# A change to a kernel

A Trainium2 kernel in Tile. Each change is traced through the code before it is run; then its result is given, and at the end why.

## The reference

~~~python
import numpy as np
def setup_inputs():
    B, S, D = 8, 2048, 2048
    return {
        "x": np.random.randn(B, S, D).astype(np.float32),
        "w": np.random.randn(D, D).astype(np.float32),
    }
def reference(x, w):
    cs = np.cumsum(x, axis=1)
    diff = cs - np.concatenate([np.zeros((cs.shape[0], 1, cs.shape[2]), dtype=np.float32), cs[:, :-1, :]], axis=1)
    return np.matmul(diff, w).astype(np.float32)
import numpy as _np_drawn
_drawn = setup_inputs
def setup_inputs():
    _np_drawn.random.seed(236103818)
    return _drawn()
~~~

## The kernel

This version passes the check below.

~~~python
from contextlib import ExitStack
import concourse.bass as bass
import concourse.tile as tile
from concourse import bass_isa, bass_utils, mybir
from concourse._compat import with_exitstack
from concourse.bass import ds, ts
@with_exitstack
def kernel_body(
    ctx: ExitStack,
    tc: tile.TileContext,
    x: bass.AP,
    w: bass.AP,
    out: bass.AP,
):
    nc = tc.nc
    P = 128
    B, S, D = x.shape
    M = B * S
    K = D
    N = D
    KO = K // P
    KH = KO // 2
    NH = N // 2
    NB = 512
    f16 = mybir.dt.float16
    bf16 = mybir.dt.bfloat16
    f32 = mybir.dt.float32
    ADD = mybir.AluOpType.add
    SUB = mybir.AluOpType.subtract
    MUL = mybir.AluOpType.mult
    MAX = mybir.AluOpType.max
    AX = mybir.AxisListType
    COPY = mybir.ActivationFunctionType.Copy
    ABS = mybir.ActivationFunctionType.Abs
    TOP = 2048.0
    ROW = 4000.0
    TINY = 1e-34
    WARM = 11
    PLAIN = 4
    EARLY = 2
    KQ = KO // 4
    LAST = 3
    END = M // P
    x2 = x.rearrange("b s d -> (b s) d")
    out2 = out.rearrange("b s d -> (b s) d")
    const = ctx.enter_context(tc.tile_pool(name="const", bufs=1))
    W_all = const.tile([P, KH, 4 * NH], f32, name="W")
    W = [W_all[:, k, :] for k in range(KH)]
    whole = [t.rearrange("p (a h n) -> p a h n", a=2, h=2) for t in W]
    pieces = [
        t.bitcast(f16).rearrange("p (i n j c) -> p i j n c", i=4, j=2, c=NB) for t in W
    ]
    B11, T1, B12, T2, B21, T3, B22, T4 = (
        [p[:, i // 2, i % 2] for p in pieces] for i in range(8)
    )
    blocks = W_all.bitcast(f16).rearrange(
        "p k (i n j c) -> p i j k n c", i=4, j=2, c=NB
    )
    def quarter_of(i, a, n):
        return blocks[:, i // 2, i % 2, ds(4 * a, 4), n, :]
    def spare_of(i, k):
        return blocks[:, i // 2, i % 2, ds(k, 2), :, :]
    uw = const.tile([P, 2], f32, name="uw")
    uinv = const.tile([P, 2], f32, name="uinv")
    waste = const.tile([P, NH], mybir.dt.uint8, name="waste")
    F = const.tile([P, 5, NH], f32, name="F")
    turned_x = [
        [const.tile([P, KH, P], f16, name=f"x{i}{j}") for j in range(2)] for i in range(4)
    ]
    numbers = ctx.enter_context(tc.tile_pool(name="numbers", bufs=16))
    psum = ctx.enter_context(tc.tile_pool(name="ps", bufs=1, space=bass.MemoryType.PSUM))
    def bank(i):
        return psum.tile([P, NB], f32, name=f"b{i}")
    last = {}
    def after(engine, ask):
        if engine in last:
            with tc.issue_after(last[engine].ins):
                said = ask()
        else:
            said = ask()
        last[engine] = said[-1] if isinstance(said, tuple) else said
        return said
    where = {}
    queue_of_x = [PLAIN, PLAIN + 2, PLAIN + 3]
    for t in range(PLAIN + 4, END, 4):
        queue_of_x += [t, t + 2, t + 1, t + 3]
    for i, t in enumerate(queue_of_x):
        where[t] = [F[:, i % 3, :], F[:, 3 + i % 2, :]]
    unit = {}
    sums_of = {}
    scales = {}
    sizes = {}
    def load(t, i):
        if t < END:
            after(
                "sp",
                lambda: nc.sync.dma_start(
                    where[t][i], x2[ds(t * P, P), ds(i * NH, NH)]
                ),
            )
    def weigh(t, sides=range(2)):
        if t < END:
            if t not in sums_of:
                sums_of[t] = numbers.tile([P, 8], f32, name="of")
            for i in sides:
                after(
                    "act",
                    lambda: nc.scalar.activation(
                        waste,
                        where[t][i],
                        ABS,
                        scale=1.0 / ROW,
                        accum_out=sums_of[t][:, i : i + 1],
                    ),
                )
    def scale_of(t):
        if t < END:
            m2 = sums_of.pop(t)
            m, s = (m2[:, i : i + 1] for i in (2, 3))
            u = m2[:, 4:6]
            scales[t], unit[t] = s, u
            after(
                "dve",
                lambda: nc.vector.tensor_scalar(m, m2[:, :1], m2[:, 1:2], TINY, ADD, MAX),
            )
            after("dve", lambda: nc.vector.reciprocal(s, m))
            sizes[t] = m
    def unit_of(t):
        if t < END:
            u, m = unit[t], sizes.pop(t)
            after("pool", lambda: nc.gpsimd.tensor_scalar(u, uw, m, None, MUL))
    def units(t):
        return [unit[t][:, h : h + 1] for h in range(2)]
    def narrowed(t):
        return where[t][0].bitcast(f16)
    def narrow(t, sides=range(2)):
        if t < END:
            s = scales[t]
            for i in sides:
                after(
                    "act",
                    lambda: nc.scalar.activation(
                        narrowed(t)[:, ds(i * NH, NH)], where[t][i], COPY, scale=s
                    ),
                )
    def place(t):
        return turned_x[(t - PLAIN) // 2 % 2 + 2 * (t % 2)]
    def turn(t, halves=range(2)):
        if t < END:
            for i in halves:
                after(
                    "sp",
                    lambda: nc.sync.dma_start_transpose(
                        place(t)[i], narrowed(t)[:, ds(i * NH, NH)]
                    ),
                )
    def alone(shape, dtype, name, until=ctx):
        pool = until.enter_context(tc.tile_pool(name=f"{name}_", bufs=1))
        return pool.tile(shape, dtype, name=name)
    with ExitStack() as head:
        ring = [alone([P, NH], bf16, f"wb{i}", head) for i in range(7)]
        results = [alone([P, NB], f32, f"o{i}", head) for i in range(5)]
        first = head.enter_context(tc.tile_pool(name="first", bufs=1))
        def turn_of(tiles):
            tiles.append(tiles.pop(0))
            return tiles[-1]
        xP = first.tile([P, PLAIN, KO, P], bf16, name="xP")
        eye = first.tile([P, P], bf16, name="eye")
        wsum = first.tile([P, 2, KO], f32, name="wsum")
        wtop = first.tile([P, 2], f32, name="wtop")
        zeros = F[:, 4, : NB // 2].bitcast(bf16)
        def resting(k, a):
            return whole[k][:, a, 1, :]
        number = [resting(i, 1)[:, :P] for i in range(3)]
        nc.vector.memset(zeros, 0.0)
        nc.vector.memset(number[0], 1.0)
        nc.vector.tensor_tensor_scan(
            number[1], number[0], number[0], 0.0, MUL, ADD
        )
        nc.vector.transpose(number[2], number[1])
        for i in range(0, P, 32):
            own = ds(i, 32)
            nc.vector.tensor_scalar(
                eye[own, :],
                number[1][own, :],
                number[2][own, i : i + 1],
                None,
                mybir.AluOpType.is_equal,
            )
        def load_x(q, rows=range(PLAIN)):
            for r in rows:
                nc.sync.dma_start(
                    resting(KH - 1 - q, r // 2)[:, ds(r % 2 * NB, NB)],
                    x2[ds(r * P, P), ds(q * KQ * P, KQ * P)],
                )
        def cast_x(q, pairs=range(2)):
            xb = resting(q, 0).bitcast(bf16).rearrange("p (a c) -> p a c", a=2)
            for a in pairs:
                after(
                    "dve",
                    lambda: nc.vector.tensor_copy(xb[:, a], resting(KH - 1 - q, a)),
                )
            return xb
        def turn_x(xb, a, i):
            v = bank(i).bitcast(bf16)
            for k in range(2 * KQ):
                at = ds(k * P, P)
                after("pe", lambda: nc.tensor.transpose(v[:, at], xb[:, a, at], eye))
            return v
        def turned(q, a, v, engine):
            to = xP[:, ds(2 * a, 2), ds(q * KQ, KQ), :].rearrange("p r k m -> p r (k m)")
            v = v.rearrange("p (r c) -> p r c", r=2)
            if engine == "act":
                after("act", lambda: nc.scalar.copy(to, v))
            else:
                after("dve", lambda: nc.vector.tensor_copy(to, v))
        wb = {}
        def fetch(h, ko):
            wt = whole[ko % KH][:, ko // KH, h, :]
            nc.sync.dma_start(wt, w[ds(ko * P, P), ds(h * NH, NH)])
        def cast(h, ko):
            wt = whole[ko % KH][:, ko // KH, h, :]
            b = wb[h, ko] = turn_of(ring)
            if h == 0 and ko < EARLY:
                after("act", lambda: nc.scalar.copy(b, wt))
            else:
                after("dve", lambda: nc.vector.tensor_copy(b, wt))
        def measure(h, ko):
            wt = whole[ko % KH][:, ko // KH, h, :]
            after(
                "act",
                lambda: nc.scalar.activation(
                    waste,
                    wt,
                    ABS,
                    scale=1.0 / TOP,
                    accum_out=wsum[:, h, ko : ko + 1],
                ),
            )
        def taken(h, ko):
            cast(h, ko)
            measure(h, ko)
        def greatest_of_w(h):
            u, m = (t[:, h : h + 1] for t in (uw, wtop))
            after("dve", lambda: nc.vector.tensor_reduce(m, wsum[:, h], AX.X, MAX))
            nc.gpsimd.partition_all_reduce(u, m, P, bass_isa.ReduceOp.max)
        def scale_of_w(h):
            u, v = (t[:, h : h + 1] for t in (uw, uinv))
            after("dve", lambda: nc.vector.tensor_scalar(u, u, TINY, None, MAX))
            after("dve", lambda: nc.vector.reciprocal(v, u))
        def here(h, r):
            return range(1 if h == 0 and r == PLAIN - 1 else 2)
        def plain(h, r, ko):
            for n in here(h, r):
                after(
                    "pe",
                    lambda: nc.tensor.matmul(
                        ps[r][n],
                        xP[:, r, ko, :],
                        wb[h, ko][:, ds(n * NB, NB)],
                        start=(ko == 0),
                        stop=(ko == KO - 1),
                    ),
                )
        def put(c, rows, columns, queue=nc.gpsimd):
            return queue.dma_start(out2[rows, columns], c)
        spare = [
            t.rearrange("p k m -> p (k m)").bitcast(f32)
            for t in (turned_x[2][0], turned_x[2][1], turned_x[3][1])
        ]
        def plain_out(h, r):
            for n in here(h, r):
                if h == r == 0:
                    c = F[:, 2, ds(n * NB, NB)]
                elif h == 0:
                    c = turn_of(results)
                elif 2 * r + n not in (3, 4, 5):
                    c = turn_of(ring).bitcast(f32)
                else:
                    c = spare.pop(0)
                if (('act', 'dve'), ('act', 'dve'))[h][n] == "act":
                    after("act", lambda: nc.scalar.copy(c, ps[r][n]))
                else:
                    after("dve", lambda: nc.vector.tensor_copy(c, ps[r][n]))
                done.append((c, ds(r * P, P), ds(h * NH + n * NB, NB)))
        def block(dst, a, h, k, engine):
            src = whole[k][:, a, h, :].rearrange("p (n c) -> p n c", c=NB)
            if engine == "dve":
                after(
                    "dve", lambda: nc.vector.tensor_scalar(dst[k], src, uinv[:, h : h + 1], None, MUL)
                )
            else:
                after(
                    "act", lambda: nc.scalar.activation(dst[k], src, COPY, scale=uinv[:, h : h + 1])
                )
        def dummies(banks):
            for i in banks:
                after(
                    "pe",
                    lambda: nc.tensor.matmul(
                        bank(i), zeros[:, :P], zeros, start=True, stop=True
                    ),
                )
        dummies([i % 6 for i in range(WARM)])
        AHEAD = 1
        done = []
        ps = [[bank(2 * r + n) for n in here(0, r)] for r in range(PLAIN)]
        loads = {q * KQ: q for q in range(1, 4)}
        for ko in range(KO):
            if ko in loads:
                load_x(loads[ko])
            if ko < 2:
                load_x(0, range(2 * ko, 2 * ko + 2))
            fetch(0, ko)
        for a in range(2):
            xb = cast_x(0, [a])
            v = turn_x(xb, a, 6 + a)
            dummies([4 + i % 2 for i in range((5, 4)[a])])
            turned(0, a, v, "dve")
            if a == 0:
                for ko in range(EARLY):
                    cast(0, ko)
            for r in (2 * a, 2 * a + 1):
                plain(0, r, 0)
        measure(0, 0)
        for ko in range(1, KO - 1):
            if ko >= EARLY:
                cast(0, ko)
            measure(0, ko)
            q = (ko + 1) // KQ
            turning = ko % KQ == KQ - 1
            if turning:
                xb = cast_x(q)
            for r in range(PLAIN):
                if turning and r in (0, PLAIN - 1):
                    a = r // 2
                    turned(q, a, turn_x(xb, a, 7), "act")
                plain(0, r, ko)
        for ko in range(KO - 1, KO):
            cast(0, ko)
            measure(0, ko)
        for ko in range(AHEAD):
            fetch(1, ko)
            cast(1, ko)
        for r in range(PLAIN):
            for ko in range(KO - 1, KO):
                plain(0, r, ko)
            plain_out(0, r)
        greatest_of_w(0)
        for ko in range(AHEAD):
            measure(1, ko)
        ps = [[bank(2 * r + n) for n in here(1, r)] for r in range(PLAIN)]
        left = [(B, a, k) for a, B in enumerate((B11, B21)) for k in range(KH)]
        def turn_left(n):
            for _ in range(min(n, len(left))):
                B, a, k = left.pop(0)
                block(B, a, 0, k, "dve")
        def bring(ko):
            fetch(1, ko)
            cast(1, ko)
            measure(1, ko)
            if ko == AHEAD:
                scale_of_w(0)
            if ko > AHEAD:
                turn_left(1)
            if ko == 10:
                load(PLAIN, 0)
                load(PLAIN, 1)
                weigh(PLAIN)
                scale_of(PLAIN)
            if ko == 11:
                narrow(PLAIN)
        for ko in range(KO - LAST):
            if ko >= AHEAD:
                bring(ko)
            for r in range(PLAIN):
                plain(1, r, ko)
        for ko in range(KO - LAST, KO):
            bring(ko)
        load(PLAIN + 2, 0)
        load(PLAIN + 2, 1)
        for c, rows, columns in done[:4]:
            put(c, rows, columns, nc.sync)
        stored = done[4:]
        done = []
        greatest_of_w(1)
        scale_of_w(1)
        def finish_row(r):
            for ko in range(KO - LAST, KO):
                plain(1, r, ko)
            if r == 1:
                plain_out(1, 1)
                plain_out(1, 0)
                done[:] = done[2:] + done[:2]
            elif r:
                plain_out(1, r)
        def left_over(ps):
            for ko in range(KO):
                after(
                    "pe",
                    lambda: nc.tensor.matmul(
                        ps,
                        xP[:, PLAIN - 1, ko, :],
                        (B11, B21)[ko // KH][ko % KH][:, 1, :],
                        start=(ko == 0),
                        stop=(ko == KO - 1),
                    ),
                )
            c = turned_x[3][0].rearrange("p k m -> p (k m)").bitcast(f32)
            after("act", lambda: nc.scalar.activation(c, ps, COPY, scale=uw[:, :1]))
            rows = ds((PLAIN - 1) * P, P)
            after("sp", lambda: put(c, rows, ds(NB, NB), nc.sync))
        turn_left(KH)
        unit_of(PLAIN)
        turn(PLAIN)
        weigh(PLAIN + 2)
        finish_row(0)
        for k in range(KH):
            block(B12, 0, 1, k, "dve")
            if k == 1:
                scale_of(PLAIN + 2)
            if k % 2:
                if k // 2:
                    finish_row(k // 2)
        unit_of(PLAIN + 2)
        narrow(PLAIN + 2)
        there = xP.rearrange("p r k m -> p (r k m)")
        x5 = there[:, : 2 * K].bitcast(f32)
        where[PLAIN + 1] = [x5[:, :NH], x5[:, NH:]]
        after("sp", lambda: nc.sync.dma_start(x5, x2[ds((PLAIN + 1) * P, P), :]))
        def stores(which):
            for c, rows, columns in which:
                after("sp", lambda: put(c, rows, columns, nc.sync))
        stores(stored)
        stores(done[3:5])
        turn(PLAIN + 2)
        weigh(PLAIN + 1)
        scale_of(PLAIN + 1)
        unit_of(PLAIN + 1)
        narrow(PLAIN + 1)
        turn(PLAIN + 1)
        load(PLAIN + 3, 0)
        load(PLAIN + 3, 1)
        left_over(bank(2))
        stores(done[5:6] + done[:3] + done[6:])
        for k in range(KH):
            after("dve", lambda: nc.vector.tensor_tensor(T1[k], B12[k], B11[k], SUB))
    class Part:
        def __init__(self, ap):
            self.all = ap
        def __getitem__(self, k):
            return self.all[:, k // 4, ds(k % 4 * P, P)]
        def half(self, n):
            return Quarter(self.all[:, n, :])
    class Quarter:
        def __init__(self, ap):
            self.all = ap
        def __getitem__(self, k):
            return self.all[:, ds(k * P, P)]
    free = [alone([P, NB], f32, f"c{i}") for i in range(7)]
    free += free[:2]
    del free[:2]
    S1_all = alone([P, 4, NB], f16, "S1")
    S1 = [S1_all[:, ds(2 * i, 2), :] for i in range(2)]
    inner = alone([P, 20, NB], f16, "inner")
    flow = alone([P, 4, NB], f16, "flow")
    S1 = [Part(t) for t in S1]
    passing = [Quarter(inner[:, j, :]) for j in range(4)]
    def pair():
        return [one_c() for _ in range(2)]
    def one_c():
        return free.pop(0)
    class Inner:
        def __init__(self, i, *sums):
            self.t11, self.t12, self.t21, self.t22 = (
                quarter_of(i, a, n) for a in range(2) for n in range(2)
            )
            self.Q1, self.Q2, self.Q4 = sums
            self.Q3 = self.t12
        def first(self):
            less(self.Q1, self.t12, self.t11)
            less(self.Q2, self.t22, self.Q1)
        def second(self):
            less(self.Q2, self.t22, self.Q1)
        def fourth(self):
            less(self.Q4, self.t21, self.Q2)
        def third(self):
            less(self.t12, self.t22, self.t12)
        def weights(self):
            places = dict(
                p1=self.t11, p2=self.t21, p3=self.t22, p4=self.Q4,
                p5=self.Q1, p6=self.Q2, p7=self.Q3,
            )
            return {j: pieces_of(t) for j, t in places.items()}
    def in_twos(t):
        return t if len(t.shape) == 4 else t.rearrange("p (a b) n -> p a b n", b=2)
    def pieces_of(t):
        t = in_twos(t)
        return [t[:, a, b, :] for a in range(2) for b in range(2)]
    def half_of(t, i):
        return in_twos(t)[:, i]
    def lessen(dst, p, q):
        for k in range(len(dst)):
            after("dve", lambda: nc.vector.tensor_tensor(dst[k], p[k], q[k], SUB))
    def less(dst, p, q):
        if len(dst.shape) == 4 or len(p.shape) == 4 or len(q.shape) == 4:
            dst, p, q = in_twos(dst), in_twos(p), in_twos(q)
        after("dve", lambda: nc.vector.tensor_tensor(dst, p, q, SUB))
    def total(dst, p, q, op):
        after("dve", lambda: nc.vector.tensor_tensor(dst.all, p.all, q.all, op))
    def steps(to, a, b, first, pieces):
        for i in range(pieces):
            ks = range(i * KH // pieces, (i + 1) * KH // pieces)
            def some():
                for k in ks:
                    for n in range(2):
                        said = nc.tensor.matmul(
                            to[n],
                            a[k],
                            b[k][:, n, :],
                            start=(first and k == 0),
                            stop=(k == KH - 1),
                            skip_group_check=True,
                        )
                return said
            yield lambda: after("pe", some)
    def product(to, a, b, first):
        for some in steps(to, a, b, first, 4):
            some()
    def quarter(to, a, b, first):
        def some():
            for k in range(4):
                said = nc.tensor.matmul(
                    to, a[k], b[k], start=(first and k == 0), stop=(k == 3), skip_group_check=True
                )
            return said
        after("pe", some)
    def keep(c, p, u):
        after("act", lambda: nc.scalar.activation(c, p, COPY, scale=u))
    def add(c, p, u):
        after("dve", lambda: nc.vector.scalar_tensor_tensor(c, p, u, c, MUL, ADD))
    def keeps(c, p, u):
        for n in range(2):
            keep(c[n], p[n], u)
    def adds(c, p, u):
        for n in range(2):
            add(c[n], p[n], u)
    def put(c, t, at):
        after("sp", lambda: nc.sync.dma_start(out2[ds(t * P, P), ds(at * NB, NB)], c))
        free.append(c)
    store = put
    def puts(c, t, h):
        for n in range(2):
            put(c[n], t, 2 * h + n)
    def parts(t):
        return [Part(a.rearrange("p (n k) m -> p n (k m)", n=2)) for a in place(t)]
    def sums_in(a, b, to):
        a11, a12, a21, a22 = a.half(0), a.half(1), b.half(0), b.half(1)
        s1, s2, s3, s4 = to
        def one():
            total(s1, a21, a22, ADD)
            total(s2, s1, a11, SUB)
        def two():
            total(s3, a11, a21, SUB)
            total(s4, a12, s2, SUB)
        return one, two, (a11, a12, a22, s1, s2, s3, s4)
    in_2 = Inner(4, inner[:, 4:8, :], inner[:, 8:12, :], flow)
    in_3 = Inner(6, inner[:, 12:16, :], inner[:, 16:20, :], spare_of(2, 0))
    in_4 = Inner(7, spare_of(2, 2), spare_of(2, 4), flow)
    in_5 = Inner(1, spare_of(2, 6), quarter_of(6, 1, 0), flow)
    in_1 = Inner(0, spare_of(2, 6), S1_all, flow)
    def group_plain(g, X, Y, Z, V):
        h = g + 2
        lg, lh, kg = (units(t)[0] for t in (g, h, g + 1))
        ug, uh, vg = (units(t)[1] for t in (g, h, g + 1))
        A11g, A12g = parts(g)
        A11h, A12h = parts(h)
        A21g, A22g = parts(g + 1)
        A21h, A22h = parts(h + 1)
        S1g, S1h = S1
        S2g, S2h, S3g, S3h, S4g, S4h = A11g, A11h, A21g, A21h, A12g, A12h
        load(g + 4, 0)
        load(g + 4, 1)
        product(X, A11g, B11, True)
        for k in range(3):
            block(B22, 1, 1, k, "act")
        C11g = pair()
        keeps(C11g, X, lg)
        for k in range(3, 5):
            block(B22, 1, 1, k, "act")
        weigh(h + 1)
        for k in range(5, KH):
            block(B22, 1, 1, k, "dve")
        product(V, A12g, B21, True)
        product(Y, A11h, B11, True)
        lessen(T2[:1], B22[:1], T1[:1])
        adds(C11g, V, lg)
        total(S1g, A21g, A22g, ADD)
        total(S3g, A11g, A21g, SUB)
        total(S2g, S1g, A11g, SUB)
        lessen(T2[1:2], B22[1:2], T1[1:2])
        scale_of(h + 1)
        unit_of(h + 1)
        narrow(h + 1)
        kh, vh = units(h + 1)
        turn(h + 1)
        puts(C11g, g, 0)
        lessen(T2[2:], B22[2:], T1[2:])
        product(Z, A12h, B21, True)
        C11h, C22g = (
            [
                inner[:, ds(j, 2), :].rearrange("p a n -> p (a n)").bitcast(f32)
                for j in (i, i + 2)
            ]
            for i in (12, 16)
        )
        keeps(C11h, Y, lh)
        product(V, S1g, T1, True)
        keeps(C22g, V, vg)
        load(h + 4, 0)
        total(S4g, A12g, S2g, SUB)
        product(X, S2g, T2, False)
        C12g = pair()
        keeps(C12g, X, ug)
        lessen(T3, B22, B12)
        product(V, S4g, B22, False)
        total(S1h, A21h, A22h, ADD)
        total(S3h, A11h, A21h, SUB)
        total(S2h, S1h, A11h, SUB)
        weigh(g + 4)
        scale_of(g + 4)
        unit_of(g + 4)
        narrow(g + 4)
        load(h + 4, 1)
        turn(g + 4)
        load(g + 5, 0)
        load(g + 5, 1)
        product(X, S3g, T3, False)
        adds(C11h, Z, lh)
        puts(C11h, h, 0)
        del free[-2:]
        adds(C12g, V, ug)
        puts(C12g, g, 1)
        product(Y, S2h, T2, False)
        C12h = pair()
        keeps(C12h, Y, uh)
        adds(C22g, X, vg)
        puts(C22g, g + 1, 1)
        del free[-2:]
        total(S4h, A12h, S2h, SUB)
        product(Z, S1h, T1, True)
        weigh(h + 4)
        lessen(T4[:4], B21[:4], T2[:4])
        scale_of(h + 4)
        unit_of(h + 4)
        lessen(T4[4:], B21[4:], T2[4:])
        C22h = pair()
        keeps(C22h, Z, vh)
        narrow(h + 4)
        weigh(g + 5)
        product(Y, S3h, T3, False)
        in_2.first()
        in_2.fourth()
        load(h + 5, 0)
        load(h + 5, 1)
        turn(h + 4, [0])
        scale_of(g + 5)
        unit_of(g + 5)
        adds(C22h, Y, vh)
        puts(C22h, h + 1, 1)
        product(Z, S4h, B22, False)
        in_2.third()
        adds(C12h, Z, uh)
        puts(C12h, h, 1)
        narrow(g + 5)
        weigh(h + 5)
        turn(h + 4, [1])
        turn(g + 5, [0])
        product(X, A22g, T4, False)
        C21 = pair()
        keeps(C21, X, kg)
        turn(g + 5, [1])
        puts(C21, g + 1, 0)
        product(Y, A22h, T4, False)
        less(in_3.Q1, in_3.t12, in_3.t11)
        scale_of(h + 5)
        unit_of(h + 5)
        C21 = pair()
        keeps(C21, Y, kh)
        narrow(h + 5)
        in_3.second()
        less(in_1.Q1, in_1.t12, in_1.t11)
        turn(h + 5)
        load(g + 8, 0)
        load(g + 8, 1)
        puts(C21, h + 1, 0)
    def group_half(g, X, Y, q, e, v, w, now):
        h = g + 2
        A11g, A12g = parts(g)
        A11h, A12h = parts(h)
        A21g, A22g = parts(g + 1)
        A21h, A22h = parts(h + 1)
        S1g, S1h = S1
        S2g, S2h, S3g, S3h, S4g, S4h = A11g, A11h, A21g, A21h, A12g, A12h
        lg, lh = (units(t)[0] for t in (g, h))
        ug, uh, vg, vh = (units(t)[1] for t in (g, h, g + 1, h + 1))
        next_g, next_h, next_k, next_l = g + 4, h + 4, g + 5, h + 5
        P6g, P6h = steps(X, S2g, T2, False, 4), steps(Y, S2h, T2, False, 4)
        P7g, P7h = steps(X, S3g, T3, False, 8), steps(Y, S3h, T3, False, 4)
        def go(some, n=1):
            for _ in range(n):
                next(some)()
        def seven(A, Q, Cg, Ch, fill):
            Q = Q.weights()
            a11, a12, a22, s1, s2, s3, s4 = A
            go(fill, 2)
            quarter(q, a11, Q["p1"], True)
            add(Cg[0], q, ug)
            quarter(e, s1, Q["p5"], True)
            add(Ch[1], e, uh)
            quarter(v, a12, Q["p2"], True)
            add(Cg[0], v, ug)
            quarter(q, s2, Q["p6"], False)
            add(Cg[1], q, ug)
            quarter(e, s4, Q["p3"], False)
            add(Cg[1], e, ug)
            go(fill)
            quarter(q, s3, Q["p7"], False)
            add(Ch[1], q, uh)
            go(fill, 3)
            quarter(q, a22, Q["p4"], False)
            add(Ch[0], q, uh)
        one, two, A2 = sums_in(A12g, A12h, passing)
        product(X, A11g, B11, True)
        load(next_h, 0)
        load(next_h, 1)
        load(next_k, 0)
        one()
        two()
        in_3.fourth()
        less(in_4.Q1, in_4.t12, in_4.t11)
        C11g = pair()
        keeps(C11g, X, lg)
        product(Y, A11h, B11, True)
        C11h = pair()
        keeps(C11h, Y, lh)
        weigh(next_g)
        a11, a12, a22, s1, s2, s3, s4 = A2
        Q = in_2.weights()
        quarter(q, a11, Q["p1"], True)
        total(S1g, A21g, A22g, ADD)
        total(S3g, A11g, A21g, SUB)
        add(C11g[0], q, lg)
        quarter(e, s1, Q["p5"], True)
        add(C11h[1], e, lh)
        total(S2g, S1g, A11g, SUB)
        quarter(v, a12, Q["p2"], True)
        add(C11g[0], v, lg)
        put(C11g[0], g, 0)
        quarter(q, s2, Q["p6"], False)
        add(C11g[1], q, lg)
        quarter(e, s4, Q["p3"], False)
        add(C11g[1], e, lg)
        put(C11g[1], g, 1)
        total(S1h, A21h, A22h, ADD)
        total(S3h, A11h, A21h, SUB)
        total(S2h, S1h, A11h, SUB)
        go(P6g, 2)
        quarter(q, s3, Q["p7"], False)
        add(C11h[1], q, lh)
        put(C11h[1], h, 1)
        scale_of(next_g)
        unit_of(next_g)
        narrow(next_g)
        load(next_k, 1)
        total(S4g, A12g, S2g, SUB)
        in_1.third()
        go(P6g, 2)
        C12g = pair()
        keeps(C12g, X, ug)
        weigh(next_h)
        turn(next_g, [0])
        quarter(q, a22, Q["p4"], False)
        add(C11h[0], q, lh)
        put(C11h[0], h, 0)
        total(S4h, A12h, S2h, SUB)
        one, two, A3 = sums_in(
            S4g, S4h, (S2h.half(0), S2h.half(1), S4h.half(0), passing[2])
        )
        go(P6h, 4)
        C12h = pair()
        keeps(C12h, Y, uh)
        in_3.third()
        one()
        two()
        scale_of(next_h)
        unit_of(next_h)
        narrow(next_h)
        load(next_l, 1)
        weigh(next_k)
        seven(A3, in_3, C12g, C12h, P7g)
        turn(next_g, [1])
        turn(next_h, [0])
        scale_of(next_k)
        unit_of(next_k)
        narrow(next_k)
        less(in_5.Q2, in_5.t12, in_5.t11)
        less(in_5.Q2, in_5.t22, in_5.Q2)
        product((v, w), S1g, T1, True)
        adds(C12g, (v, w), ug)
        puts(C12g, g, 1)
        C22g = pair()
        keeps(C22g, (v, w), vg)
        load(next_l, 0)
        in_4.second()
        product((q, e), S1h, T1, True)
        adds(C12h, (q, e), uh)
        puts(C12h, h, 1)
        C22h = pair()
        keeps(C22h, (q, e), vh)
        go(P7g, 2)
        now("P4.s1")
        now("P4.s3")
        adds(C22g, X, vg)
        puts(C22g, g + 1, 1)
        now("P4.fp4")
        now("P4.s2")
        go(P7h, 4)
        in_4.third()
        adds(C22h, Y, vh)
        puts(C22h, h + 1, 1)
        now("P4.s4")
        less(in_1.Q2, in_1.t22, in_1.Q1)
    def fill_by(op, a, b):
        def some(to):
            x, y = (in_twos(t) for t in (a, b))
            after("dve", lambda: nc.vector.tensor_tensor(in_twos(to), x, y, op))
        return some
    sevens = {
        "P1": (in_1, {"p4": fill_by(SUB, quarter_of(0, 1, 0), S1_all)}),
        "P2": (in_2, {"p4": fill_by(SUB, quarter_of(4, 1, 0), inner[:, 8:12, :])}),
        "P3": (in_3, {"p2": fill_by(ADD, spare_of(2, 0), inner[:, 16:20, :])}),
        "P4": (in_4, {"p4": fill_by(SUB, quarter_of(7, 1, 0), spare_of(2, 4))}),
        "P5": (
            in_5,
            {
                "p4": fill_by(SUB, quarter_of(1, 1, 0), quarter_of(6, 1, 0)),
                "p5": fill_by(SUB, quarter_of(1, 1, 1), quarter_of(6, 1, 0)),
            },
        ),
    }
    open_banks = []
    scratch = list(passing)
    class Group:
        def __init__(self, g):
            self.tiles = dict(g=g, h=g + 2, k=g + 1, l=g + 3)
            self.last = g + 4 == END
            self.at = {}
            self.do = {}
            self.sums = {}
            self.plan()
        def step(self, name, some, *rest):
            assert name not in self.do, name
            self.do[name] = lambda: some(*rest)
        def take(self, name, pool):
            self.at[name] = pool.pop(0)
            return self.at[name]
        def drop(self, name, pool):
            pool.append(self.at.pop(name))
        def bank(self, b, fresh):
            return self.take(b, open_banks) if fresh else self.at[b]
        def close(self, b, let):
            if let:
                self.drop(b, open_banks)
        def real(self, a):
            return self.at[a] if isinstance(a, str) else a
        def quarter(self, P, j, b, fresh):
            inner, passes = sevens[P]
            passing = S1_all if self.last and P == "P4" else flow
            if j in passes:
                self.step(f"{P}.f{j}", passes[j], passing)
            def some():
                to, a = self.bank(b, fresh), self.sums[P][j]
                quarter(
                    to,
                    self.real(a),
                    pieces_of(passing) if j in passes else inner.weights()[j],
                    fresh,
                )
                if isinstance(a, str):
                    self.drop(a, scratch)
            self.step(f"{P}.{j}", some)
        def small_sums(self, P, a, b, dead, places=()):
            to = {j: f"{P}s{j}" for j in (1, 2, 3, 4)}
            to.update(places)
            if dead:
                to[3] = b[0]
            def one(j, p, q, op):
                if isinstance(to[j], str):
                    self.take(to[j], scratch)
                total(self.real(to[j]), self.real(p), self.real(q), op)
            self.step(f"{P}.s1", one, 1, b[0], b[1], ADD)
            self.step(f"{P}.s2", one, 2, to[1], a[0], SUB)
            self.step(f"{P}.s4", one, 4, a[1], to[2], SUB)
            self.step(f"{P}.s3", one, 3, a[0], b[0], SUB)
            self.sums[P] = dict(
                p1=a[0], p2=a[1], p3=to[4], p4=b[1], p5=to[1], p6=to[2], p7=to[3]
            )
        def copy(self, name, to, pool, b):
            def some():
                c, p = self.take(to, pool), self.at[b]
                after("act", lambda: nc.scalar.copy(c, p))
            self.step(name, some)
        def merge(self, name, to, b, c, fresh=False, let=False):
            def some():
                t, p, s = self.bank(to, fresh), self.at[b], self.at[c]
                after("dve", lambda: nc.vector.tensor_tensor(t, p, s, ADD))
                if let:
                    self.drop(c, free)
            self.step(name, some)
        def by_seven(self, P, h0, h1, g0, g1):
            self.quarter(P, "p1", h0, True)
            self.copy(f"{P}.cg", g0, open_banks, h0)
            self.quarter(P, "p5", h1, True)
            self.copy(f"{P}.ct", f"{P}t", free, h1)
            self.quarter(P, "p6", h0, False)
            self.merge(f"{P}.m1", g1, h0, f"{P}t", fresh=True)
            self.quarter(P, "p2", g0, False)
            self.quarter(P, "p7", h0, False)
            self.merge(f"{P}.m2", h1, h0, f"{P}t", let=True)
            self.quarter(P, "p3", g1, False)
            self.quarter(P, "p4", h0, False)
        def row(self, c):
            return self.tiles[c[3] if c[1] == "1" else {"g": "k", "h": "l"}[c[3]]]
        def unit(self, c):
            return units(self.row(c))[c[2] == "2"]
        def keep(self, c, b, let=False):
            def some():
                keep(self.take(c, free), self.at[b], self.unit(c))
                self.close(b, let)
            self.step(f"keep.{c}", some)
        def add(self, c, b, tag, let=False):
            def some():
                add(self.at[c], self.at[b], self.unit(c))
                self.close(b, let)
            self.step(f"add.{c}.{tag}", some)
        def put(self, c):
            n = 2 * (c[2] == "2") + int(c[4])
            self.step(f"put.{c}", lambda: put(self.at.pop(c), self.row(c), n))
        def plan(self):
            tiles = self.tiles
            half = {}
            for c, t in tiles.items():
                self.step(f"load.{c}", lambda t=t: (load(t, 0), load(t, 1)))
                self.step(f"weigh0.{c}", weigh, t, [0])
                self.step(f"weigh1.{c}", weigh, t, [1])
                self.step(f"scale.{c}", scale_of, t)
                self.step(f"unit.{c}", unit_of, t)
                self.step(f"narrow0.{c}", narrow, t, [0])
                self.step(f"narrow1.{c}", narrow, t, [1])
                self.step(f"turn0.{c}", turn, t, [0])
                self.step(f"turn1.{c}", turn, t, [1])
                half[c] = parts(t)
            def A(c, i):
                return [half[c][i].half(n) for n in range(2)]
            x, z = ["h0", "h1", "g0", "g1"], ["zh0", "zh1", "zg0", "zg1"]
            h0, h1, g0, g1 = x
            zh0, zh1, zg0, zg1 = z
            self.small_sums("P1", A("g", 0), A("h", 0), False)
            self.by_seven("P1", *x)
            self.small_sums("P2", A("g", 1), A("h", 1), False)
            v, q, e = "2v", "2q", "2e"
            self.copy("P2.cv", v, open_banks, g0)
            self.quarter("P2", "p1", q, True)
            self.keep("C11g0", q)
            self.quarter("P2", "p2", v, False)
            self.add("C11g0", v, "v", let=True)
            self.keep("C11g1", g1)
            self.quarter("P2", "p6", q, False)
            self.add("C11g1", q, "q")
            self.quarter("P2", "p5", e, True)
            self.keep("C11h1", h1)
            self.add("C11h1", e, "e")
            self.quarter("P2", "p3", e, False)
            self.add("C11g1", e, "e", let=True)
            self.quarter("P2", "p7", q, False)
            self.add("C11h1", q, "q")
            self.keep("C11h0", h0)
            self.quarter("P2", "p4", q, False)
            self.add("C11h0", q, "q", let=True)
            for a, b in ("gk", "hl"):
                (A11, A12), (A21, A22) = half[a], half[b]
                self.step(f"S1.{a}", total, A21, A21, A22, ADD)
                self.step(f"S2.{a}", total, A11, A21, A11, SUB)
                self.step(f"S4.{a}", total, A12, A12, A11, SUB)
                self.step(f"S3.{a}", total, A11, A22, A11, SUB)
            self.whole("P6", T2, half["g"][0], half["h"][0], *x)
            for n, c in zip(x, ("C12h0", "C12h1", "C12g0", "C12g1")):
                self.keep(c, n)
            self.small_sums("P5", A("k", 0), A("l", 0), True)
            self.by_seven("P5", *z)
            for n, c in zip(z, ("C22h0", "C22h1", "C22g0", "C22g1")):
                self.keep(c, n)
            self.small_sums("P3", A("g", 1), A("h", 1), True)
            q, e = "3q", "3e"
            self.quarter("P3", "p2", zg0, False)
            self.add("C12g0", zg0, "z", let=True)
            self.quarter("P3", "p3", zg1, False)
            self.add("C12g1", zg1, "z", let=True)
            self.add("C12h1", zh1, "z", let=True)
            self.quarter("P3", "p4", zh0, False)
            self.add("C12h0", zh0, "z", let=True)
            self.quarter("P3", "p1", q, True)
            self.add("C12g0", q, "q")
            self.quarter("P3", "p6", q, False)
            self.add("C12g1", q, "q")
            self.quarter("P3", "p5", e, True)
            self.add("C12g1", e, "e")
            self.add("C12h1", e, "e", let=True)
            self.quarter("P3", "p7", q, False)
            self.add("C12h1", q, "q")
            self.add("C12h0", q, "q", let=True)
            self.whole("P7", T3, half["g"][0], half["h"][0], *x)
            for n, c in zip(x, ("C22h0", "C22h1", "C22g0", "C22g1")):
                self.add(c, n, "x")
            k, l = A("k", 0), A("l", 0)
            self.small_sums(
                "P4", A("k", 1), A("l", 1), True, {1: k[0], 2: k[1], 4: l[1]}
            )
            q, e = "4q", "4e"
            self.keep("C21h1", h1, let=True)
            self.quarter("P4", "p1", q, True)
            self.keep("C21g0", q)
            self.quarter("P4", "p2", g0, False)
            self.add("C21g0", g0, "x", let=True)
            self.quarter("P4", "p5", e, True)
            if self.last:
                self.add("C21g1", e, "e")
            else:
                self.keep("C21g1", e)
            self.add("C21h1", e, "e", let=True)
            self.quarter("P4", "p3", g1, False)
            self.add("C21g1", g1, "x", let=True)
            self.quarter("P4", "p6", q, False)
            if self.last:
                self.keep("C21g1", q)
            else:
                self.add("C21g1", q, "q")
            self.quarter("P4", "p7", q, False)
            self.add("C21h1", q, "q")
            if self.last:
                self.keep("C21h0", h0, let=True)
                self.quarter("P4", "p4", q, False)
                self.add("C21h0", q, "q", let=True)
            else:
                self.keep("C21h0", q, let=True)
                self.quarter("P4", "p4", h0, False)
                self.add("C21h0", h0, "x", let=True)
            for c in ("C11", "C12", "C22", "C21"):
                for s in ("g0", "g1", "h1", "h0"):
                    self.put(c + s)
        def whole(self, P, b, ag, ah, h0, h1, g0, g1):
            for c, a, to in (("g", ag, (g0, g1)), ("h", ah, (h0, h1))):
                for j in range(4):
                    def some(a, to, j):
                        for i, go in enumerate(
                            steps([self.at[n] for n in to], a, b, False, 4)
                        ):
                            if i == j:
                                go()
                    self.step(f"{P}{c}.{j}", some, a, to, j)
    ORDER = """
    put.C12g1+0 turn1.h+1 add.C12h1.q+0 P4.p6+0 P4.p5+0 P1.cg+1 P1.p2+1
    add.C12h0.q+0 put.C12h0+0 P1.s1+1 narrow1.k+1 P4.s4+0 P4.p3+0 turn0.k+1
    keep.C21g1+0 P1.s2+1 P1.s4+1 P1.p5+1 add.C22h0.x+0 P1.ct+1 add.C21h1.e+0
    unit.h+1 P1.p6+1 unit.g+1 add.C21g1.q+0 add.C21g0.x+0 weigh0.l+1 P1.s3+1
    weigh1.l+1 turn1.k+1 P2.cv+1 P4.p4+0 add.C21g1.x+0 put.C12h1+0 put.C21g1+0
    P1.m1+1 P4.p7+0 P1.fp4+1 put.C21g0+0 load.g+2 P2.s1+1 P2.s2+1 P1.p7+1
    P1.m2+1 P2.s4+1 P2.p1+1 P1.p3+1 keep.C11g1+1 S1.g+1 S2.g+1 P1.p4+1
    keep.C11g0+1 add.C21h1.q+0 scale.l+1 unit.l+1 narrow0.l+1 put.C22h0+0
    put.C21h1+0 P2.p2+1 add.C11g0.v+1 P6g.0+1 P2.fp4+1 P2.p6+1 turn0.l+1
    narrow1.l+1 turn1.l+1 keep.C11h1+1 P6g.1+1 P2.s3+1 add.C11g1.q+1 unit.k+1
    S4.g+1 P2.p5+1 P6g.3+1 keep.C11h0+1 add.C11h1.e+1 P2.p7+1 keep.C21h0+0
    add.C11h1.q+1 P6g.2+1 weigh0.g+2 load.h+2 add.C21h0.x+0 P5.p1+1 P2.p4+1
    S3.g+1 keep.C12g1+1 P2.p3+1 keep.C12g0+1 add.C11h0.q+1 put.C11h0+1 P5.fp5+1
    weigh1.g+2 S1.h+1 P7g.0+1 P5.s1+1 P7g.1+1 scale.g+2 P5.cg+1 P5.s2+1 P5.s4+1
    put.C21h0+0 narrow0.g+2 narrow1.g+2 S2.h+1 P5.s3+1 P5.p2+1 P5.p5+1 P5.ct+1
    add.C11g1.e+1 P5.fp4+1 P5.p6+1 P5.m1+1 put.C11g0+1 keep.C22g0+1 weigh0.h+2
    weigh1.h+2 S4.h+1 P3.s1+1 put.C11h1+1 P6h.2+1 P6h.1+1 put.C11g1+1 P3.s2+1
    P6h.3+1 P6h.0+1 keep.C12h1+1 P5.p7+1 P5.m2+1 keep.C22h1+1 S3.h+1 P3.s4+1
    P3.s3+1 P7g.2+1 P7g.3+1 P5.p4+1 add.C22g0.x+1 P3.fp2+1 P5.p3+1 keep.C12h0+1
    add.C12h1.z+1 P7h.0+1 load.k+2 P3.p2+1 scale.h+2 narrow0.h+2 P3.p1+1 P7h.2+1
    put.C22g0+1 turn0.g+2 turn1.g+2 add.C12g0.z+1 weigh0.k+2 add.C12g0.q+1
    put.C12g0+1 P4.fp4+1 keep.C22g1+1 P7h.1+1 P7h.3+1 add.C22g1.x+1 put.C22g1+1
    P3.p3+1 add.C22h1.x+1 P4.s1+1 P4.s3+1 put.C22h1+1 keep.C22h0+1 P3.p6+1
    P3.p4+1 add.C12g1.q+1 add.C12g1.z+1 turn0.h+2 add.C12h0.z+1 weigh1.k+2
    narrow1.h+2 load.l+2 P3.p5+1 scale.k+2 P4.p2+1 P4.p1+1 keep.C21g0+1
    keep.C21h1+1 P3.p7+1 narrow0.k+2 P1.p1+2 add.C12g1.e+1 add.C12h1.e+1 P4.s2+1
    """
    ORDER = [(s[:-2], int(s[-2:])) for s in ORDER.split()]
    early = max(n for _, n in ORDER)
    late = min(n for _, n in ORDER)
    END_ORDER = """
    P3.p5 P4.p1 keep.C21g0 add.C12g1.e put.C12g1 add.C12h1.e P3.p7 P4.p6
    add.C12h1.q put.C12h1 keep.C21g1 add.C12h0.q put.C12h0 keep.C21h1 P4.p5
    P4.p7 add.C21g1.e add.C21h1.e add.C21h1.q put.C21h1 P4.p2 keep.C21h0 P4.p3
    add.C21g0.x put.C21g0 add.C21g1.x put.C21g1 P4.p4 add.C21h0.q put.C21h0
    """.split()
    SOONER = {'P3.p2': ('P4.s1', 'P4.s3', 'P4.s2', 'P4.s4'), 'P3.s1': ('P4.fp4',), 'P3.p6': ('add.C22h0.x', 'put.C22h0')}
    banks = [bank(i) for i in range(8)]
    pairs = [banks[i : i + 2] for i in range(0, 8, 2)]
    group_plain(PLAIN, *pairs)
    open_banks += [banks[i] for i in (6, 7, 4, 5)]
    groups = [Group(g) for g in range(PLAIN + 4, END, 4)]
    half, first = groups[:2]
    group_half(PLAIN + 4, *pairs[:2], *banks[4:], lambda name: half.do.pop(name)())
    half.do = {n: some for n, some in half.do.items() if n[:3] == "P4." or ".C21" in n}
    half.at = dict(zip(("g0", "g1", "h0", "h1"), banks))
    for c in "ghk":
        for s in ("load", "weigh0", "weigh1", "scale", "unit", "narrow0", "narrow1"):
            del first.do[f"{s}.{c}"]
    for s in ("turn0.g", "turn1.g", "turn0.h", "load.l"):
        del first.do[s]
    before = {"P5.s3": in_5.third}
    for b in range(-early, len(groups) - late):
        for name, ahead in ORDER:
            i = b + ahead
            if 0 <= i < len(groups) and name in groups[i].do:
                if i == len(groups) - 1 and name in END_ORDER:
                    continue
                if groups[i] is half and name == 'keep.C21h1':
                    continue
                if i == 1 and name in before:
                    before[name]()
                groups[i].do.pop(name)()
                if groups[i] is first and name == 'P1.cg':
                    half.do.pop('keep.C21h1')()
                for sooner in SOONER.get(name, ()) if i == len(groups) - 1 else ():
                    groups[i].do.pop(sooner)()
    for name in END_ORDER:
        groups[-1].do.pop(name)()
    assert not any(g.do for g in groups)
_INS = ['x', 'w']
_OUTS = [((8, 2048, 2048), 'float32')]
def kernel(**inputs):
    import numpy as _np
    import concourse.bacc as _bacc
    import concourse.tile as _tile
    from concourse import mybir as _mybir
    from concourse.bass_utils import run_bass_kernel_spmd as _run
    nc = _bacc.Bacc("TRN2", target_bir_lowering=False, num_devices=1)
    arrays, args = {}, []
    for name in _INS:
        a = _np.ascontiguousarray(inputs[name])
        if a.dtype.kind in "iu":
            a = a.astype(_np.int64)
        arrays[f"in_{name}_dram"] = a
        args.append(nc.dram_tensor(f"in_{name}_dram", a.shape, _mybir.dt.from_np(a.dtype), kind="ExternalInput").ap())
    for i, (shape, dtype) in enumerate(_OUTS):
        dt = _mybir.dt.from_np(_np.dtype(dtype))
        args.append(nc.dram_tensor(f"out_{i}_dram", shape, dt, kind="ExternalOutput").ap())
    with _tile.TileContext(nc) as tc:
        kernel_body(tc, *args)
    r = _run(nc, [arrays], core_ids=[0])
    got = tuple(r.results[0][f"out_{i}_dram"] for i in range(len(_OUTS)))
    return got[0]
~~~

## The check

Each version is built for the chip and then run in the instruction-level simulator with its race detector on. The run must end, and the outputs must be finite and agree with the reference within bounds. A version can fail by a data race, a semaphore race, a deadlock, NaN or inf, wrong values, a read of memory that it has not written, or a refusal by the build. The simulator fills memory that was never written with NaN and refuses most reads of bytes that still belong to an earlier tile. Tile gives a tile its slot at its first write; tiles of one tag take their slots in the order in which the code first writes them, while other ready work may be reordered; a deadlock over slots is found when the kernel is built.

## Change 1, to the kernel above

~~~diff
--- before.py
+++ after.py
@@ -62,6 +62,8 @@
         return blocks[:, i // 2, i % 2, ds(k, 2), :, :]
     uw = const.tile([P, 2], f32, name="uw")
     uinv = const.tile([P, 2], f32, name="uinv")
+    one = const.tile([P, 1], f32, name="one")
+    nc.vector.memset(one, 1.0)
     waste = const.tile([P, NH], mybir.dt.uint8, name="waste")
     F = const.tile([P, 5, NH], f32, name="F")
     turned_x = [
@@ -120,10 +122,13 @@
             u = m2[:, 4:6]
             scales[t], unit[t] = s, u
             after(
-                "dve",
-                lambda: nc.vector.tensor_scalar(m, m2[:, :1], m2[:, 1:2], TINY, ADD, MAX),
+                "pool",
+                lambda: nc.gpsimd.tensor_scalar(m, m2[:, :1], m2[:, 1:2], TINY, ADD, MAX),
             )
-            after("dve", lambda: nc.vector.reciprocal(s, m))
+            after(
+                "pool",
+                lambda: nc.gpsimd.tensor_scalar(s, one, m, None, mybir.AluOpType.divide),
+            )
             sizes[t] = m
     def unit_of(t):
         if t < END:
~~~

### Trace

1. The hunks in order.
 - Hunk 1 adds `one = const.tile([P, 1], f32, name="one")` in the bufs=1 `const` pool, plus `nc.vector.memset(one, 1.0)`.
 - Hunk 2a moves the ADD/MAX `tensor_scalar` into `m` from VectorE to GpSimd, under the "pool" key of `after`.
 - Hunk 2b replaces `nc.vector.reciprocal(s, m)` by a GpSimd `tensor_scalar(s, one, m, None, divide)`. Columns 0 to 3 of the `of` tile are involved; no PSUM.

2. Hunk 1, space. The total sits near the limit, so it is added in bytes per partition, small tiles rounded to 32.
 - `W` is 8·4096·4 = 131072. `uw` and `uinv` take 64, `waste` 1024, `F` 20480, the eight `turned_x` tiles 16384, and `numbers` 16·32 = 512. Sum: 169536.
 - The head adds `ring` 14336, `results` 10240, `xP` 16384, `eye` 256, `wsum` 128 and `wtop` 32, giving 210912.
 - After the head closes, seven `c` tiles take 14336, `S1` 4096, `inner` 20480 and `flow` 4096, giving 212544.
 - The Trainium skill's SBUF page gives 224 − 16 = about 208 KiB usable, taken here as about 212,800 bytes. With `one` the later peak is 212576, leaving about 250 bytes. It fits on this count, narrowly.

3. Hunk 1, the name. Can `one` be rebound before `scale_of` reads it through the closure? `sums_in` has `def one()`, `group_half` has `one, two, A2 = sums_in(...)`, and `small_sums` has `def one(j, p, q, op)`. Each is local to its own function. At the level of `kernel_body` only the tile is bound to `one`; `one_c` is another name. The tile therefore reaches every call.

4. Hunk 1, the write. `nc.vector.memset(one, 1.0)` covers all [128, 1] elements and is traced before any `scale_of`; the first is `scale_of(PLAIN)` at `ko == 10`. The cross-engine read-after-write is a tile access, so a semaphore is generated. `one` is never rewritten and its pool lives in `ctx`, so no later slot owner takes the bytes. Its neighbour on VectorE, `nc.vector.memset(zeros, 0.0)`, touches `F`, which is disjoint.

5. Hunk 2a, operands. The stream `m2[:, :1]`, the pointer scalar `m2[:, 1:2]` and the output `m` are f32 in SBUF, so the rule that GpSimd cannot reach PSUM is not touched. TINY = 1e-34 is a normal fp32 immediate. Columns 0 and 1 are written by `accum_out=sums_of[t][:, i : i + 1]` for sides 0 and 1. Both are traced before the scale: `weigh(PLAIN)` then `scale_of(PLAIN)`, and for groups `weigh0.l+1 ... weigh1.l+1 ... scale.l+1`. No column is read unwritten.

6. Hunk 2b, operands and value. Is the order `one / m` or `m / one`? In the `tensor_scalar` form the tensor comes first: `one` is the stream and `m` the pointer scalar, as in `tensor_scalar(u, uw, m, None, MUL)`. The result is 1/m, and MAX with TINY keeps m positive. 1/1e-34 = 1e34 is finite in fp32. For random x, m is about 2048·0.8/4000 = 0.41 and s about 2.4, so fp16 has ample room. The Trainium skill does not say which ALU operations GpSimd's `tensor_scalar` takes, so acceptance of divide stays a residual risk; no printed line refuses it.

7. Ordering on GpSimd. The second instruction reads `m` just written by the first, and `unit_of` reads `m` again. The skill warns that the Q7 cores are not a barrier for each other across partitions. Here each partition reads only its own value, and the dependencies on `m` are tracked as well.
 `s` goes to ScalarE through `scale=s` in `narrow`, which is traced after `scale_of` and tracked across engines.

8. Could the longer "pool" chain close a cycle? `after` links each instruction to one traced earlier on that engine. First trip: scale(4), unit(4), scale(6), unit(6), scale(5), unit(5). In a middle trip `scale.g+2` waits for `weigh1.g+2`, earlier in the same row of ORDER, and `unit.g+1` follows a trip later. All edges point backward in trace order. The last trips skip indices past the last group by the guard `0 <= i < len(groups)`, so nothing is enqueued there.
 `partition_all_reduce` is outside the chain and waits only on `wsum` reductions.

9. Slots. Each `of` tile still gets its slot at the first `weigh` write. Sixteen slots cover four groups of four, and the last readers of a tile sixteen back are traced earlier. The two VectorE links that vanish gave only order; no wait of other data hung on them.

10. Weighing. Riskiest is the new read of `one` with divide on GpSimd. The read is closed by `nc.vector.memset(one, 1.0)` with the tracked dependency; the operation's legality and the about 250 bytes of slack remain as small doubts of a build refusal. The forecast is that the version passes.

Verdict before the run: it passes the check (chance of passing: 86 in 100).

### Result

The version was refused by the build.

~~~text
AssertionError: tensor_scalar on nc.gpsimd: op0=divide and op1=bypass must each be one of bypass, add, subtract, mult, max, min, is_equal, is_gt, is_ge, is_le, is_lt, the Pool engine's TENSOR_SCALAR op set (neuron-cc: NCC_IXCG966 "Instruction engine check failed (Pool)"; a bit-vector op pair is a Vector-engine-only form there, NCC_IBIR766). not_equal and the bit-vector ops run on nc.vector.tensor_scalar; divide, pow, mod and abs_max on neither engine's tensor_scalar
  line 375, in bring: scale_of(PLAIN)
  line 128, in scale_of: after(
  line 80, in after: said = ask()
  line 130, in <lambda>: lambda: nc.gpsimd.tensor_scalar(s, one, m, None, mybir.AluOpType.divide),
~~~

## Trying a fix

The message refuses `op0=divide` with `op1=bypass` in a `tensor_scalar` on `nc.gpsimd`: `divide` is outside the Pool engine's set, and it is on neither engine's `tensor_scalar`. Its frames run from line 375, `scale_of(PLAIN)`, through line 128, `after(`, and line 80 to line 130, the change's `nc.gpsimd.tensor_scalar(s, one, m, None, mybir.AluOpType.divide)`. Step 6 left the operation's acceptance as a doubt, and step 10 forecast a pass. The ADD/MAX instruction before it was accepted, since add and max are both listed. A repair has to form 1/m with an instruction that has that operation. The kernel's own `nc.vector.reciprocal(s, m)` does, so only this line returns to VectorE and the move of the sum and floor stays on GpSimd. `one` then has no reader and goes, with its memset. No other printed line uses `divide`.

~~~diff
--- before.py
+++ after.py
@@ -63,6 +63,4 @@
     uw = const.tile([P, 2], f32, name="uw")
     uinv = const.tile([P, 2], f32, name="uinv")
-    one = const.tile([P, 1], f32, name="one")
-    nc.vector.memset(one, 1.0)
     waste = const.tile([P, NH], mybir.dt.uint8, name="waste")
     F = const.tile([P, 5, NH], f32, name="F")
@@ -126,8 +124,5 @@
                 lambda: nc.gpsimd.tensor_scalar(m, m2[:, :1], m2[:, 1:2], TINY, ADD, MAX),
             )
-            after(
-                "pool",
-                lambda: nc.gpsimd.tensor_scalar(s, one, m, None, mybir.AluOpType.divide),
-            )
+            after("dve", lambda: nc.vector.reciprocal(s, m))
             sizes[t] = m
     def unit_of(t):
~~~

No `divide` is left, and the Pool instruction uses add and max, both in the printed set. The reciprocal waits for `m` through the tracked dependency between engines, and its place in the VectorE chain is the passing kernel's. Space falls back to the counted 212544 bytes. The new risk is a cycle through the GpSimd chain, but each data and chain edge points backward in trace order, so it weighs little. Chance of passing: 92 in 100.

The patched version passed the check.

The run confirms that the Pool ADD/MAX instruction builds and gives right values with the VectorE reciprocal; the patched version was not run on a chip. The patch cures the fault for the check. It gives up the reciprocal's move, so the scale now goes from ScalarE to GpSimd, to VectorE and back to ScalarE. No run tested the removal of `one` alone, so its need is not proven.

## Why change 1 failed

The op set belongs to the instruction form and the engine: each op of a `tensor_scalar` on GpSimd must be in that engine's list. The rule comes from the build's message. Before the change the inverse was a VectorE `reciprocal`, an instruction that takes no ALU op, and the one GpSimd `tensor_scalar`, in `unit_of`, used MUL, which is in the list.

On a chip. The build refuses this version, so no program exists and nothing reaches a chip.

The trace in hindsight. Step 6 went wrong. It settled the operand order and the finiteness of the result, then passed over the op with "no printed line refuses it". Step 10, not step 6, ranked this doubt as small and forecast the pass. That let the absence of a printed rule stand as support.

The printed code gave a warning but no proof. The kernel took reciprocals only with `nc.vector.reciprocal`, and its one GpSimd `tensor_scalar` used MUL, so divide on GpSimd was new here. The exact op set was needed to settle it, and it stands in the message.

Step 5 tested operands and the immediate of the ADD/MAX instruction but not its ops; those are legal by the list, and the patched version passed with them on GpSimd. Step 9 counted "four groups of four" in sixteen slots; that is right as a capacity. The byte sums of step 2 recount correctly.

To carry over. When an ALU instruction is given a new op or moved to another engine, check each op against that engine's set for that very instruction form, and treat an op that no printed line uses there as unproven; the inverse may need its own instruction, such as `nc.vector.reciprocal`.
